# A change to a kernel

A Trainium2 kernel in Tile for eight cores. Each change is traced through the code before it is run; then its result is given, and at the end why.

## The inputs

From the reference program:

~~~python
D_MODEL = 2048
BATCH = 1
SEQ = 512
DEPTH = 2
CHUNK = 64
EPS = 1e-6
NEG = -1e30
CONV_K = 4
HD_A = 128
W_A = D_MODEL // 2
H_A = W_A // HD_A
LOOKBACK = 8
BAND = (LOOKBACK + 1) * CHUNK
REL_MAX = 256
H_B = 4
W_B = D_MODEL // 2
HD_B = W_B // H_B
FORGET_BIAS = 3.0
W_C = D_MODEL // 2
N_BLK_C = 8
BLK_C = W_C // N_BLK_C
C_RG = 8.0
HD_D = 128
W_D = D_MODEL // 2
H_D = W_D // HD_D
EV_SIZES = (W_A, W_A, W_A, W_A, W_B, W_B, W_B, W_B, W_B, 2 * H_B)
OD_SIZES = (W_C, W_C, W_D, W_D, W_D, W_D, H_D, H_D)
EV_IN = sum(EV_SIZES)
OD_IN = sum(OD_SIZES)
W_EV = W_A + W_B
W_OD = W_C + W_D
N_EVEN = (DEPTH + 1) // 2
N_ODD = DEPTH // 2
kernel_name = "hybrid_chunkattn_mlstm_rglru_gdn"
~~~

The reference program's inputs, by name, type and shape, before any split over the cores:

~~~text
x: bfloat16 [1, 512, 2048]
ev_norm: bfloat16 [1, 2048]
ev_w_in: bfloat16 [1, 2048, 9224]
ev_if_bias: bfloat16 [1, 8]
ev_qn_gain: bfloat16 [1, 128]
ev_kn_gain: bfloat16 [1, 128]
ev_rel_bias: bfloat16 [1, 8, 513]
ev_w_out: bfloat16 [1, 2048, 2048]
od_norm: bfloat16 [1, 2048]
od_w_in: bfloat16 [1, 2048, 6160]
od_conv_c_w: bfloat16 [1, 4, 1024]
od_conv_c_b: bfloat16 [1, 1024]
od_gate_w: bfloat16 [1, 8, 128, 256]
od_gate_b: bfloat16 [1, 2048]
od_lambda: bfloat16 [1, 1024]
od_conv_d_w: bfloat16 [1, 4, 3072]
od_a_log: bfloat16 [1, 8]
od_dt_bias: bfloat16 [1, 8]
od_onorm: bfloat16 [1, 128]
od_w_out: bfloat16 [1, 2048, 2048]
~~~

## The kernel

This version passes the check below. Parts that the changes do not touch are left out, as marked.

~~~python
import math
import ml_dtypes
import numpy as np
import concourse.bass as bass
from concourse import mybir
F32 = mybir.dt.float32
BF = mybir.dt.bfloat16
HF = mybir.dt.float16
ACT = mybir.ActivationFunctionType
OP = mybir.AluOpType
AX = mybir.AxisListType
ALL = ("core_a", "core_b", "hbm")
GROUPS = [list(range(8))]
S = 512
D = 2048
EPS = 1e-6
NEG = -1e30
BLOCKS = [(0, 256), (256, 256)]
def input_shard_spec():
    return {
        "ev_rel_bias": (None, ALL, None),
        "ev_w_out": (None, None, ALL),
# ... lines 23 to 31 left out
def _tables():
    i = np.arange(128)
    s, t = i[:, None], i[None, :]
    tabs = [
        (s == t),
        np.ones((128, 128)),
        (s <= t),
        (s + t == 127),
        np.where(s <= t, 0.0, NEG),
        np.where(t < s, 0.0, NEG),
    ]
    strip = np.zeros((128, 512))
    q, c = i[:, None], np.arange(512)[None, :]
    strip[(c >= 448) & (q < 64)] = NEG
    tabs.append(strip)
    for l in range(7):
        b = 1 << l
# ... lines 49 to 54 left out
def kernel(tc, ins, outs):
    nc = tc.nc
    V, A, G, T = nc.vector, nc.scalar, nc.gpsimd, nc.tensor
    out = outs[0]
    x = ins["x"]
    w1 = ins["ev_w_in"]
    w2 = ins["od_w_in"]
    import contextlib
    with contextlib.ExitStack() as es:
        P = es.enter_context(tc.tile_pool(name="pers", bufs=1))
        l1 = contextlib.ExitStack()
        PJ = es.enter_context(tc.tile_pool(name="pj", bufs=2, space=bass.MemoryType.PSUM))
        PSL = [l1.enter_context(tc.tile_pool(name="pa1", bufs=3, space=bass.MemoryType.PSUM)),
               l1.enter_context(tc.tile_pool(name="pb1", bufs=3, space=bass.MemoryType.PSUM))]
        cur = {"P": l1.enter_context(tc.tile_pool(name="l1p", bufs=1)), "W": l1.enter_context(tc.tile_pool(name="l1w", bufs=2))}
        shared = {"w2f": "xt", "wo2": "wqb", "w2z": "wq"}
        layer1 = {"zrow", "qln", "wka", "wkb", "wv", "wza", "wob", "wzb", "xT", "qhT", "khT", "va", "vb", "kbT", "qbT", "sza", "szb", "Mbc",
                  "strip", "dgx0", "dgx1", "dgx2", "dgx3", "xs", "vecs", "gcols", "gcol", "att0", "att1", "mls0", "mls1"}
        single = {"junk", "junk2", "rel_row", "relq", "rqT"}
        def pers(name, shape, dt=BF):
            pool = cur["P"] if name in layer1 else P
            return pool.tile(shape, dt, name=name, tag=shared.get(name, name))
        def wk(tag, shape, dt=BF, bufs=None):
            return cur["W"].tile(shape, dt, name=tag, tag=tag, bufs=1 if tag in single else bufs)
        def pj():
            return PJ.tile([128, 512], F32, name="pjt", tag="pjt")
        def pa(dt=F32):
            return PSL[0].tile([128, 512 if dt == F32 else 1024], dt, name="pat", tag="pat")
        def pb(dt=F32):
            return PSL[1].tile([128, 512 if dt == F32 else 1024], dt, name="pbt", tag="pbt")
        sp = nc.sync.partition_id()
        gp_ = nc.gpsimd.partition_id()
        A.preload_act_table_set("natural_log_exp_and_others")
        def const_col(name, val, n=1):
            t = pers(name, [128, n], F32)
            V.memset(t[:], val)
            return t
        c_eps = const_col("c_eps", EPS)
        c_lnq = const_col("c_lnq", -0.5 * math.log(128.0))
        c_one = const_col("c_one", 1.0)
        zrow = pers("zrow", [128, S], F32)
        V.memset(zrow[:], 0.0)
        tabs_np = _tables()
        tabs_d = nc.inline_tensor(tabs_np, name="tabs")
        ntab = tabs_np.shape[1]
        tabs = pers("tabs", [128, ntab])
        nc.sync.dma_start(out=tabs[:, 0:256], in_=tabs_d[:, 0:256])
        NV = 25
        gcols = pers("gcols", [16, 128])
        vecs = pers("vecs", [NV, 128])
        nc.scalar.dma_start(out=gcols[:], in_=ins["ev_norm"][0].rearrange("(k p) -> k p", p=128))
        rel_d = nc.dram_tensor("rel_scratch", [1, 768], BF)
        nc.gpsimd.dma_start(out=rel_d[:, 0:513], in_=ins["ev_rel_bias"][0])
        nc.gpsimd.dma_start(out=rel_d[:, 513:768].rearrange("a (c o) -> a c o", o=1), in_=ins["ev_rel_bias"][0, 0:1, 512:513].unsqueeze(1).to_broadcast([1, 255, 1]))
        sc_row = pers("sc_row", [1, 32])
        nc.gpsimd.dma_start(out=vecs[2:3, :], in_=ins["ev_qn_gain"][:, :])
        nc.gpsimd.dma_start(out=vecs[3:4, :], in_=ins["ev_kn_gain"][:, :])
        nc.gpsimd.dma_start(out=sc_row[0:1, 0:8], in_=ins["ev_if_bias"][0:1, :])
        nc.gpsimd.dma_start(out=sc_row[0:1, 8:9], in_=ins["od_a_log"][0:1, 0:1])
        nc.gpsimd.dma_start(out=sc_row[0:1, 9:10], in_=ins["od_dt_bias"][0:1, 0:1])
        relq = wk("relq", [128, 512])
        nc.gpsimd.dma_start(out=relq[:], in_=bass.AP(rel_d, 129, [[1, 128], [1, 512]]))
        eye = np.eye(8)
        hot_np = np.concatenate([np.repeat(np.eye(4), 2, axis=0), eye], axis=1)
        hot_d = nc.inline_tensor(hot_np.astype(ml_dtypes.bfloat16), name="onehot")
        nc.gpsimd.dma_start(out=sc_row[0:1, 10:22], in_=hot_d[bass.ds(gp_, 1), :])
        nc.gpsimd.dma_start(out=vecs[0:2, :], in_=ins["od_norm"][0].rearrange("(k p) -> k p", p=128))
        nc.gpsimd.dma_start(out=vecs[4:8, :], in_=ins["od_conv_c_w"][0])
        nc.gpsimd.dma_start(out=vecs[8:9, :], in_=ins["od_conv_c_b"][:, :])
        nc.gpsimd.dma_start(out=vecs[9:10, :], in_=ins["od_gate_b"][0:1, bass.ds(gp_ * 128, 128)])
        nc.gpsimd.dma_start(out=vecs[10:11, :], in_=ins["od_gate_b"][0:1, bass.ds(gp_ * 128 + 1024, 128)])
        nc.gpsimd.dma_start(out=vecs[11:12, :], in_=ins["od_lambda"][:, :])
        for g in range(3):
            nc.gpsimd.dma_start(out=vecs[12 + 4 * g:16 + 4 * g, :], in_=ins["od_conv_d_w"][0, :, bass.ds(gp_ * 128 + 1024 * g, 128)])
        nc.gpsimd.dma_start(out=vecs[24:25, :], in_=ins["od_onorm"][:, :])
        xt = pers("xt", [128, 4, D])
        xv = x[0].rearrange("(n p) d -> p n d", p=128)
        for n in range(4):
            eng = nc.sync if n % 2 == 0 else nc.scalar
            eng.dma_start(out=xt[:, n, :], in_=xv[:, n, :])
        def wload(eng, pid, dst, src, c0, n):
            eng.dma_start(out=dst, in_=src[0, :, bass.ds(c0, n)].rearrange("(k p) c -> p k c", p=128))
        wq = pers("wq", [128, 16, 128])
        wka = pers("wka", [128, 16, 128])
        wv = pers("wv", [128, 16, 264])
        wza = pers("wza", [128, 16, 128])
        wqb = pers("wqb", [128, 16, 256])
        wkb = pers("wkb", [128, 16, 256])
        wob = pers("wob", [128, 16, 128])
        wzb = pers("wzb", [128, 16, 128])
        h2 = sp // 2
        wload(nc.sync, sp, wq[:], w1, sp * 128, 128)
        wload(nc.sync, sp, wka[:], w1, sp * 128 + 1024, 128)
        wload(nc.sync, sp, wv[:, :, 0:128], w1, sp * 128 + 2048, 128)
        wload(nc.sync, sp, wv[:, :, 128:256], w1, sp * 128 + 6144, 128)
        nc.sync.dma_start(out=wv[:, :, 256:264], in_=w1[0, :, 9216:9224].rearrange("(k p) c -> p k c", p=128))
        nc.sync.dma_start(out=tabs[:, 256:1280], in_=tabs_d[:, 256:1280])
        wload(nc.sync, sp, wqb[:], w1, h2 * 256 + 4096, 256)
        wload(nc.sync, sp, wkb[:], w1, h2 * 256 + 5120, 256)
        wload(nc.sync, sp, wza[:], w1, sp * 128 + 3072, 128)
        wload(nc.sync, sp, wob[:], w1, sp * 128 + 7168, 128)
        wload(nc.sync, sp, wzb[:], w1, sp * 128 + 8192, 128)
        xs = pers("xs", [128, 4, 256])
        nc.sync.dma_start(out=xs[:], in_=x[0, :, bass.ds(sp * 256, 256)].rearrange("(n p) c -> p n c", p=128))
        wo1 = pers("wo1", [128, 16, 256])
        nc.sync.dma_start(out=wo1[:], in_=ins["ev_w_out"][0].rearrange("(k p) c -> p k c", p=128))
        w2f = pers("w2f", [128, 16, 5, 128])
        w2z = pers("w2z", [128, 16, 144])
# ... lines 163 to 165 left out
        wload(nc.sync, sp, w2z[:, :, 0:128], w2, sp * 128 + 5120, 128)
        for j, c0 in ((2, 3072), (1, 2048), (3, 4096), (4, 1024)):
            wload(nc.sync, sp, w2f[:, :, j, :], w2, sp * 128 + c0, 128)
        gw = pers("gw", [128, 256])
        nc.sync.dma_start(out=gw[:], in_=ins["od_gate_w"][0, 0])
        wo2 = pers("wo2", [128, 16, 256])
        nc.sync.dma_start(out=wo2[:], in_=ins["od_w_out"][0].rearrange("(k p) c -> p k c", p=128))
        ident = tabs[:, 0:128]
        ones = tabs[:, 128:256]
        J = tabs[:, 384:512]
        m_incl = tabs[:, 512:640]
        m_str = tabs[:, 640:768]
        stripm = tabs[:, 768:1280]
        lvT = [tabs[:, 1280 + 128 * l:1408 + 128 * l] for l in range(7)]
        lv0 = tabs[:, 1280 + 896:1280 + 1024]
        identf = pers("identf", [128, 128], F32)
        onesf = pers("onesf", [128, 128], F32)
        Uf = pers("Uf", [128, 128], F32)
        V.tensor_copy(identf[:], ident)
        V.tensor_copy(onesf[:], ones)
        pv = pa(BF)
        T.transpose(pv[:, 0:16], gcols[:], ident[0:16, 0:16])
        gcol = pers("gcol", [128, 16], F32)
        V.tensor_copy(gcol[:], pv[:, 0:16])
        vc = pers("vc", [128, NV], F32)
        def col(j):
            return vc[:, j - 16:j - 15]
        def rsqrt_cols(name, ss, n, inv):
            r = wk(name, [128, 4], F32)
            A.activation(r[:, 0:n], ss, ACT.Ln, scale=inv, bias=c_eps[:])
            A.activation(r[:, 0:n], r[:, 0:n], ACT.Exp, scale=-0.5)
            return r
        def bcast_cols(dst_psum, cols, n):
            for i in range(n):
                dg = wk("dgf", [128, 128], F32)
                V.tensor_scalar(dg[:], identf[:], cols[:, i:i + 1], None, OP.mult)
                T.matmul(dst_psum[:, i * 128:(i + 1) * 128], lhsT=onesf[:], rhs=dg[:], start=True, stop=True)
        xT = pers("xT", [128, 16, S], HF)
        ssx = pers("ssx", [128, 8], F32)
        ssa = pers("ssa", [128, 4], F32)
        dgx = []
        XA = 1088
        for n in range(4):
            junk = wk("junk", [128, XA])
            A.activation(junk[:], xt[:, n, 0:XA], ACT.Square, accum_out=ssx[:, 2 * n:2 * n + 1])
            junk2 = wk("junk2", [128, D - XA])
            V.tensor_tensor_reduce(junk2[:], xt[:, n, XA:D], xt[:, n, XA:D], 1.0, 0.0, OP.mult, OP.add, ssx[:, 2 * n + 1:2 * n + 2])
            V.tensor_tensor(ssa[:, n:n + 1], ssx[:, 2 * n:2 * n + 1], ssx[:, 2 * n + 1:2 * n + 2], OP.add)
            r = rsqrt_cols("rx", ssa[:, n:n + 1], 1, 1.0 / D)
            dg = pers("dgx%d" % n, [128, 128], HF)
            V.tensor_scalar(dg[:], ident, r[:, 0:1], None, OP.mult)
            dgx.append(dg)
        for k in range(16):
            pt = pa() if k % 2 == 0 else pb()
            for n in range(4):
                T.matmul(pt[:, n * 128:(n + 1) * 128], lhsT=xt[:, n, k * 128:(k + 1) * 128], rhs=dgx[n][:], start=True, stop=True)
            if k % 2 == 0:
                V.tensor_scalar(xT[:, k, :], pt[:], gcol[:, k:k + 1], None, OP.mult)
            else:
                A.activation(xT[:, k, :], pt[:], ACT.Copy, scale=gcol[:, k:k + 1])
        khT = pers("khT", [128, S], HF)
        va = pers("va", [128, 4, 128])
        vb = pers("vb", [128, 4, 129])
# ... lines 229 to 236 left out
        V.memset(hal[:, :, 0:3], 0.0)
        hst = pers("hst", [128, S], F32)
        sbf = [pers("sbf%d" % i, [128, 128]) for i in range(5)]
        def sig_ln(z, n, tag, dt=F32, split=True):
            e = wk(tag, [128, n], F32)
            A.activation(e[:], z, ACT.Exp, scale=-1.0)
            A.activation(e[:], e[:], ACT.Ln, bias=c_one[:])
            return e
        def silu_into(dst, z, n, tag):
            e = sig_ln(z, n, tag)
            A.activation(e[:], e[:], ACT.Exp, scale=-1.0)
            V.tensor_tensor(dst, z, e[:], OP.mult)
        def proj(wt, sel, src, t0, nt):
            p = pj()
            for k in range(16):
                T.matmul(p[:, 0:nt], lhsT=sel(wt, k), rhs=src(k), start=(k == 0), stop=(k == 15))
            return p
        qhT = pers("qhT", [128, S], HF)
        qbT = pers("qbT", [128, 2, S])
        gc = pers("gc", [128, 2, 4], F32)
        ysend = [pers("ysend%d" % b, [128, 2, BLOCKS[b][1]]) for b in range(len(BLOCKS))]
        att = [pers("att%d" % b, [128, BLOCKS[b][1]], F32) for b in range(len(BLOCKS))]
        mls = [pers("mls%d" % b, [128, BLOCKS[b][1]], F32) for b in range(len(BLOCKS))]
        full = lambda k: xT[:, k, :]
        pv = pb(BF)
        T.transpose(pv[:, 0:NV], vecs[:], ident[0:NV, 0:NV])
        V.tensor_copy(vc[:], pv[:, 0:NV])
        psc = pb()
        T.matmul(psc[:, 0:22], lhsT=ones[0:1, :], rhs=sc_row[0:1, 0:22], start=True, stop=True)
        scb = pers("scb", [128, 22], F32)
        V.tensor_copy(scb[:], psc[:, 0:22])
        nexpal = pers("nexpal", [128, 1], F32)
        A.activation(nexpal[:], scb[:, 8:9], ACT.Exp)
        V.tensor_scalar(nexpal[:], nexpal[:], -1.0, None, OP.mult)
        gqs = pers("gqs", [128, 1], F32)
        V.tensor_scalar(gqs[:], col(18), 128.0 ** -0.5, None, OP.mult)
        def qk_norm(wt, dst, gain):
            p = proj(wt, lambda w, k: w[:, k, :], full, 0, S)
            sq = wk("qsq", [128, S])
            A.activation(sq[:], p[:], ACT.Square)
            p2 = pb()
            T.matmul(p2[:], lhsT=ones, rhs=sq[:], start=True, stop=True)
            lg = wk("qln", [128, S], F32)
            A.activation(lg[:], p2[:], ACT.Ln, scale=1.0 / 128, bias=c_eps[:])
            A.activation(lg[:], lg[:], ACT.Exp, scale=-0.5)
            V.scalar_tensor_tensor(dst, p[:], gain, lg[:], OP.mult, OP.mult)
        qk_norm(wq, qhT[:], gqs[:])
        qk_norm(wka, khT[:], col(19))
        for ti in range(4):
            p = pj()
            for k in range(16):
                T.matmul(p[:, 0:264], lhsT=xT[:, k, ti * 128:(ti + 1) * 128], rhs=wv[:, k, :], start=(k == 0), stop=(k == 15))
            A.copy(va[:, ti, :], p[:, 0:128])
            V.tensor_copy(vb[:, ti, 0:128], p[:, 128:256])
            hs = wk("hs", [128, 2, 4], F32)
            V.tensor_tensor(hs[:], p[:, 256:264].rearrange("p (a h) -> p a h", a=2), scb[:, 0:8].rearrange("p (a h) -> p a h", a=2), OP.add)
            V.tensor_tensor(hs[:], hs[:], scb[:, 10:14].unsqueeze(1).to_broadcast([128, 2, 4]), OP.mult)
            V.tensor_reduce(gc[:, :, ti], hs[:], AX.X, OP.add)
        V.tensor_copy(Uf[:], tabs[:, 256:384])
        li, lp = gc[:, 0, :], gc[:, 1, :]
        ab = wk("gab", [128, 3, 4], F32)
        V.scalar_tensor_tensor(ab[:, 0, :], lp, -1.0, lp, OP.mult, OP.max)
        A.activation(ab[:, 1, :], ab[:, 0, :], ACT.Exp, scale=-1.0)
        A.activation(ab[:, 2, :], ab[:, 1, :], ACT.Ln, bias=c_one[:])
        V.scalar_tensor_tensor(lfc[:], lp, 0.0, ab[:, 2, :], OP.min, OP.subtract)
        pF = pb()
        for ti in range(4):
            T.matmul(pF[:, ti:ti + 1], lhsT=Uf[:], rhs=lfc[:, ti:ti + 1], start=True, stop=(ti == 0))
            for j in range(ti):
                T.matmul(pF[:, ti:ti + 1], lhsT=onesf[:], rhs=lfc[:, j:j + 1], start=False, stop=(j == ti - 1))
        V.tensor_copy(fcol[:], pF[:, 0:4])
        V.tensor_tensor(acol[:], li, fcol[:], OP.subtract)
        pac = pb()
        bcast_cols(pac, acol, 4)
        V.tensor_tensor_scan(Mbc[:], pac[:], zrow[:], 0.0, OP.max, OP.add)
        Md = wk("Md", [128, S], F32, bufs=1)
        for i in range(4):
            G.tensor_tensor(Md[:, i * 128:(i + 1) * 128], Mbc[:, i * 128:(i + 1) * 128], m_incl, OP.subtract)
        pM = pb()
        mcol = pers("mcol", [128, 4], F32)
        for i in range(4):
            T.matmul(pM[:, i:i + 1], lhsT=Mbc[0:1, i * 128:(i + 1) * 128], rhs=onesf[0:1, 0:1], start=True, stop=True)
        V.tensor_tensor(mcol[:], pM[:, 0:4], fcol[:], OP.add)
        A.activation(mcol[:], mcol[:], ACT.Exp, scale=-1.0)
        strip = pers("strip", [128, 512])
        ptq = pb(BF)
        for j in range(4):
            T.transpose(ptq[:, j * 128:(j + 1) * 128], relq[:, j * 128:(j + 1) * 128], ident)
        rqT = wk("rqT", [128, 512])
        V.tensor_copy(rqT[:], ptq[:, 0:512])
        pst = pb()
        for j in range(4):
            jj = 3 - j
            T.matmul(pst[:, j * 128:(j + 1) * 128], lhsT=rqT[:, jj * 128:(jj + 1) * 128], rhs=J, start=True, stop=True)
        V.tensor_tensor(strip[:], pst[:], stripm, OP.add)
        lam = col(27)
        sl = pers("sl", [128, 4], F32)
        V.scalar_tensor_tensor(sl[:, 0:1], lam, -1.0, lam, OP.mult, OP.max)
        A.activation(sl[:, 1:2], sl[:, 0:1], ACT.Exp, scale=-1.0)
        A.activation(sl[:, 2:3], sl[:, 1:2], ACT.Ln, bias=c_one[:])
        V.tensor_scalar(sl[:, 3:4], lam, -1.0, 0.0, OP.mult, OP.max)
        u4 = pers("u4", [128, 1], F32)
        n4 = pers("n4", [128, 1], F32)
        V.tensor_tensor(u4[:], sl[:, 2:3], sl[:, 3:4], OP.add)
        V.tensor_scalar(u4[:], u4[:], 8.0, None, OP.mult)
        V.tensor_scalar(n4[:], u4[:], -1.0, None, OP.mult)
        n8 = pers("n8", [128, 1], F32)
        V.tensor_scalar(n8[:], u4[:], -2.0, None, OP.mult)
        dgw = pers("dgw", [128, 16, 128])
        for g in range(4):
            for j in range(4):
                src = 20 + j if g == 0 else 28 + 4 * (g - 1) + j
                V.tensor_scalar(dgw[:, g * 4 + j, :], ident, col(src), None, OP.mult)
        def attention(ti):
            b, i = ti // 2, ti % 2
            nk = (ti + 1) * 128
            psx = pa()
            T.matmul(psx[:, 0:nk], lhsT=qhT[:, ti * 128:(ti + 1) * 128], rhs=khT[:, 0:nk], start=True, stop=False)
            T.matmul(psx[:, 0:nk], lhsT=ident, rhs=strip[:, 512 - nk:512], start=False, stop=True)
            mx = wk("mx", [128, 3], F32)
            V.tensor_reduce(mx[:, 0:1], psx[:, 0:nk], AX.X, OP.max, negate=True)
            pe = wk("pe", [128, 512], HF)
            A.activation(pe[:, 0:nk], psx[:, 0:nk], ACT.Exp, bias=mx[:, 0:1], accum_out=mx[:, 1:2])
            V.reciprocal(mx[:, 2:3], mx[:, 1:2])
            dg = wk("dgs", [128, 128], HF)
            V.tensor_scalar(dg[:], ident, mx[:, 2:3], None, OP.mult)
            pt = pa()
            for j in range(ti + 1):
                T.matmul(pt[:, j * 128:(j + 1) * 128], lhsT=pe[:, j * 128:(j + 1) * 128], rhs=dg[:], start=True, stop=True)
            pT = wk("pT", [128, 512], HF)
            A.copy(pT[:, 0:nk], pt[:, 0:nk])
            po = pa()
            for j in range(ti + 1):
                T.matmul(po[:, 0:128], lhsT=va[:, j, :], rhs=pT[:, j * 128:(j + 1) * 128], start=(j == 0), stop=(j == ti))
            V.tensor_copy(att[b][:, i * 128:(i + 1) * 128], po[:, 0:128])
        def mlstm(b):
            t0, nt = BLOCKS[b]
            nq = nt // 128
            i0 = t0 // 128
            PTs = []
            for j in range(i0 + nq):
                tb = max(0, j * 128 - t0)
                n = nt - tb
                pS = pb()
                for c in range(2):
                    T.matmul(pS[:, 0:n], lhsT=kbT[:, c, j * 128:(j + 1) * 128], rhs=qbT[:, c, t0 + tb:t0 + nt], start=(c == 0), stop=(c == 1))
                Wt = wk("Wt", [128, nt], F32)
                if j >= i0:
                    A.activation(Wt[:, 0:128], Md[:, t0 + tb:t0 + tb + 128], ACT.Exp, scale=-1.0, bias=acol[:, j:j + 1])
                    if n > 128:
                        A.activation(Wt[:, 128:n], Mbc[:, t0 + tb + 128:t0 + nt], ACT.Exp, scale=-1.0, bias=acol[:, j:j + 1])
                else:
                    A.activation(Wt[:, 0:n], Mbc[:, t0 + tb:t0 + nt], ACT.Exp, scale=-1.0, bias=acol[:, j:j + 1])
                PT = wk("PT", [128, nt], bufs=4)
                V.scalar_tensor_tensor(PT[:, 0:n], pS[:, 0:n], 1.0 / 16, Wt[:, 0:n], OP.mult, OP.mult)
                PTs.append((tb, PT))
            phT = pb()
            for i in range(nq):
                ti = i0 + i
                pn = pb()
                for j in range(ti + 1):
                    tb, PT = PTs[j]
                    T.matmul(pn[:, 0:129], lhsT=PT[:, i * 128 - tb:(i + 1) * 128 - tb], rhs=vb[:, j, :], start=(j == 0), stop=(j == ti))
                dn = wk("dn", [128, 2], F32)
                A.activation(dn[:, 0:1], pn[:, 128:129], ACT.Abs)
                V.tensor_tensor(dn[:, 0:1], dn[:, 0:1], mcol[:, ti:ti + 1], OP.max)
                V.reciprocal(dn[:, 1:2], dn[:, 0:1])
                dg = wk("dgm", [128, 128])
                V.tensor_scalar(dg[:], ident, dn[:, 1:2], None, OP.mult)
                nm = wk("nm", [128, 128])
                A.copy(nm[:], pn[:, 0:128])
                T.matmul(phT[:, i * 128:(i + 1) * 128], lhsT=nm[:], rhs=dg[:], start=True, stop=True)
            V.tensor_copy(mls[b][:], phT[:, 0:nt])
        def gates1(b):
            t0, nt = BLOCKS[b]
            src = lambda k: xT[:, k, t0:t0 + nt]
            def zpre(wt, tag):
                p = proj(wt, lambda w, k: w[:, k, :], src, t0, nt)
                z = wk(tag, [128, nt], F32)
                V.tensor_scalar(z[:], p[:, 0:nt], -44.0, None, OP.max)
                return z
            za = zpre(wza, "z0")
            ea = sig_ln(za[:], nt, "z1")
            A.activation(ea[:], ea[:], ACT.Exp, scale=-1.0)
            V.tensor_tensor(za[:], za[:], att[b][:], OP.mult)
            V.tensor_tensor(ysend[b][:, 0, :], za[:], ea[:], OP.mult)
            ob = zpre(wob, "z2")
            eo = sig_ln(ob[:], nt, "z3")
            zb = zpre(wzb, "z4")
            ez = sig_ln(zb[:], nt, "z5")
            V.tensor_tensor(zb[:], zb[:], mls[b][:], OP.mult)
            V.tensor_tensor(eo[:], eo[:], ez[:], OP.add)
            A.activation(eo[:], eo[:], ACT.Exp, scale=-1.0)
            V.tensor_tensor(ysend[b][:, 1, :], zb[:], eo[:], OP.mult)
        for ti in range(4):
            attention(ti)
        for c in range(2):
            p = proj(wqb, lambda w, k: w[:, k, c * 128:(c + 1) * 128], full, 0, S)
            A.copy(qbT[:, c, :], p[:])
        for c in range(2):
            p = proj(wkb, lambda w, k: w[:, k, c * 128:(c + 1) * 128], full, 0, S)
            V.tensor_copy(kbT[:, c, :], p[:])
        mlstm(0)
        mlstm(1)
        def gather(name, src, free, pool, tag, bufs=1):
            dst = pool.tile([128, 8] + free, src.dtype, name=name, tag=tag, bufs=bufs)
            letters = "abc"[:len(free)]
            pat = "R p " + " ".join(letters) + " -> S p R " + " ".join(letters)
            with tc.collective(replica_groups=GROUPS, shared_outs=[dst[:]], sems=1) as cc:
                (recv,) = cc.sems
                inc = cc.remote_dma_broadcast_einops(dst[:], src, remote_sem=recv, repeat=pat)
                cc.wait_inc(recv, inc, acquire=[dst[:]])
            return dst
        def mid(b, yall):
            t0, nt = BLOCKS[b]
            nq = nt // 128
            i0 = t0 // 128
            xsend = pers("xsend%d" % b, [128, 2, nt])
            sqs = []
            for mt in range(2):
                p = pj()
                for i in range(nq):
                    T.matmul(p[:, i * 128:(i + 1) * 128], lhsT=xs[:, i0 + i, mt * 128:(mt + 1) * 128], rhs=ident, start=(i == 0), stop=False)
                for w in range(2):
                    for r in range(8):
                        T.matmul(p[:, 0:nt], lhsT=wo1[:, w * 8 + r, mt * 128:(mt + 1) * 128], rhs=yall[:, r, w, :], start=False, stop=(w == 1 and r == 7))
                V.tensor_scalar(xsend[:, mt, :], p[:, 0:nt], col(16 + mt), None, OP.mult)
                sq = wk("x1sq", [128, nt])
                A.activation(sq[:], p[:, 0:nt], ACT.Square)
                A.copy(x1T[:, mt, t0:t0 + nt], p[:, 0:nt])
                sqs.append(sq)
            pss = pb()
            for i in range(nq):
                for mt in range(2):
                    T.matmul(pss[:, i:i + 1], lhsT=sqs[mt][:, i * 128:(i + 1) * 128], rhs=ones[:, 0:1], start=(mt == 0), stop=(mt == 1))
            sss = pers("sss%d" % b, [128, nq], F32)
            V.tensor_copy(sss[:], pss[:, 0:nq])
# ... lines 474 to 482 left out
        cur["W"] = es.enter_context(tc.tile_pool(name="l2w", bufs=1))
        cur["P"] = cur["W"]
        Q = [es.enter_context(tc.tile_pool(name="qa", bufs=3, space=bass.MemoryType.PSUM)),
             es.enter_context(tc.tile_pool(name="qb", bufs=3, space=bass.MemoryType.PSUM))]
        y2g = [pers("y2g%d" % t, [128, 128]) for t in range(4)]
        y2r = [pers("y2r%d" % b, [128, BLOCKS[b][1]]) for b in range(2)]
        class Odd:
            def __init__(self, b, xall, sall):
                self.b, self.xall, self.sall = b, xall, sall
                self.t0, self.nt = BLOCKS[b]
                self.nq = self.nt // 128
                self.i0 = self.t0 // 128
            def wk(self, tag, shape, dt=BF, bufs=None):
                return wk("%s_%d" % (tag, self.b), shape, dt, bufs)
            def ps(self, dt=F32):
                return Q[self.b].tile([128, 256 if dt == F32 else 512], dt, name="q", tag="q")
            def pj(self):
                return pj()
            def silu(self, pc, name):
                nt = self.nt
                z = self.wk("cz", [128, nt], F32, 2)
                V.tensor_scalar(z[:], pc, -44.0, None, OP.max)
                e = self.wk("cze", [128, nt], F32, 2)
                A.activation(e[:], z[:], ACT.Exp, scale=-1.0)
                A.activation(e[:], e[:], ACT.Ln, bias=c_one[:])
                A.activation(e[:], e[:], ACT.Exp, scale=-1.0)
                r = self.wk(name, [128, nt])
                V.tensor_tensor(r[:], z[:], e[:], OP.mult)
                return r
            def project(self, g):
                xall = self.xall
                return proj(w2f, lambda w, k: w[:, k, g, :], lambda k: xall[:, k // 2, k % 2, :], self.t0, self.nt)
            def conv(self, g, pc):
                t0, nt = self.t0, self.nt
                p = self.project(g)
                V.tensor_tensor(hal[:, g, 3 + t0:3 + t0 + nt], p[:, 0:nt], self.R2[:], OP.mult)
                for j in range(4):
                    T.matmul(pc[:, 0:nt], lhsT=dgw[:, g * 4 + j, :], rhs=hal[:, g, t0 + j:t0 + j + nt], start=(j == 0), stop=(j == 3))
                return pc[:, 0:nt]
            def head(self):
                nq, nt, wk, xall = self.nq, self.nt, self.wk, self.xall
                ss2 = wk("ss2", [128, 4], F32)
                V.tensor_reduce(ss2[:, 0:nq], self.sall[:].rearrange("p r q -> p q r"), AX.X, OP.add)
                r2 = rsqrt_cols("r2_%d" % self.b, ss2[:, 0:nq], nq, 1.0 / D)
                prb = self.ps()
# ... lines 528 to 533 left out
                for i in range(nq):
# ... lines 535 to 537 left out
                    hs = wk("hs", [128, 2, 8], F32)
                    V.tensor_tensor(hs[:], p[:, 128:144].rearrange("p (a h) -> p a h", a=2), scb[:, 14:22].unsqueeze(1).to_broadcast([128, 2, 8]), OP.mult)
                    V.tensor_reduce(ac[:, 0:2, i], hs[:], AX.X, OP.add)
                    zr = wk("zr%d" % i, [128, 128], F32)
                    V.tensor_scalar(zr[:], p[:, 0:128], r2[:, i:i + 1], -44.0, OP.mult, OP.max)
                    silu_into(zs[:, i, :], zr[:], 128, "zre%d_%d" % (i, self.b))
                V.tensor_tensor(ac[:, 0:2, 0:nq], ac[:, 0:2, 0:nq], r2[:, 0:nq].unsqueeze(1).to_broadcast([128, 2, nq]), OP.mult)
                V.tensor_scalar(ac[:, 0, :], ac[:, 0, :], scb[:, 9:10], None, OP.add)
                apre = ac[:, 0, :]
                V.scalar_tensor_tensor(ac[:, 2, :], apre, -1.0, apre, OP.mult, OP.max)
                V.tensor_scalar(ac[:, 3, :], ac[:, 1, :], -44.0, None, OP.max)
                A.activation(ac[:, 2:4, :], ac[:, 2:4, :], ACT.Exp, scale=-1.0)
                A.activation(ac[:, 2:4, :], ac[:, 2:4, :], ACT.Ln, bias=c_one[:])
                self.beta = beta = wk("beta", [128, 4, nq], F32)
                A.activation(beta[:, 0, :], ac[:, 3, :], ACT.Exp, scale=-1.0)
                V.scalar_tensor_tensor(ac[:, 5, :], apre, 0.0, ac[:, 2, :], OP.max, OP.add)
                V.tensor_scalar(ac[:, 6, :], ac[:, 5, :], nexpal[:], None, OP.mult)
                pd = self.ps()
                T.matmul(pd[:, 0:nq], lhsT=Uf[:], rhs=ac[:, 6, :], start=True, stop=True)
                T.matmul(pd[:, nq:2 * nq], lhsT=onesf[:], rhs=ac[:, 6, :], start=True, stop=True)
                self.dc = dc = wk("dc", [128, 6, nq], F32)
                V.tensor_copy(dc[:, 0:2, :], pd[:, 0:2 * nq].rearrange("p (a q) -> p a q", a=2))
                dec, dl = dc[:, 0, :], dc[:, 1, :]
                V.tensor_scalar(dc[:, 2, :], dec, -1.0, None, OP.mult)
                V.tensor_tensor(dc[:, 3, :], dl, dec, OP.subtract)
                A.activation(dc[:, 3, :], dc[:, 3, :], ACT.Exp)
                A.activation(dc[:, 4, :], dl, ACT.Exp)
                A.activation(dc[:, 5, :], dec, ACT.Exp)
                V.tensor_tensor(beta[:, 2, :], beta[:, 0, :], dc[:, 5, :], OP.mult)
                pdb = self.ps()
# ... lines 568 to 572 left out
                for i in range(nq):
                    cs = slice(i * 128, (i + 1) * 128)
                    V.scalar_tensor_tensor(m2[:, cs], pdb[:, cs], -1.0, m_str, OP.mult, OP.add)
                    A.activation(gm[:, cs], m2[:, cs], ACT.Exp, bias=dc[:, 0, i:i + 1])
                self.E = wk("E", [128, nt])
                A.activation(self.E[:], pdb[:, 0:nt], ACT.Exp)
                for i in range(nq):
                    cs = slice(i * 128, (i + 1) * 128)
                    V.tensor_tensor(m1[:, cs], pdb[:, cs], m_incl, OP.add)
                    A.activation(gT[:, cs], m1[:, cs], ACT.Exp, bias=dc[:, 2, i:i + 1])
                self.kT = self.l2(k2, 0.0, "kT")
                pG = self.ps()
                for i in range(nq):
                    cs = slice(i * 128, (i + 1) * 128)
                    T.matmul(pG[:, cs], lhsT=self.kT[:, cs], rhs=self.kT[:, cs], start=True, stop=True)
                self.Am = wk("Am", [128, nt])
                for i in range(nq):
                    cs = slice(i * 128, (i + 1) * 128)
                    V.scalar_tensor_tensor(self.Am[:, cs], pG[:, cs], beta[:, 0, i:i + 1], gm[:, cs], OP.mult, OP.mult)
                pA = self.ps(BF)
                for i in range(nq):
                    cs = slice(i * 128, (i + 1) * 128)
                    T.transpose(pA[:, cs], self.Am[:, cs], ident)
                self.AT = wk("AT", [128, nt])
                V.tensor_copy(self.AT[:], pA[:, 0:nt])
            def l2(self, src, bias, name):
                nt = self.nt
                sq = self.wk(name + "sq", [128, nt])
                V.tensor_tensor(sq[:], src[:], src[:], OP.mult)
                p2 = self.ps()
                T.matmul(p2[:, 0:nt], lhsT=ones, rhs=sq[:], start=True, stop=True)
                lg = self.wk(name + "ln", [128, nt], F32)
                A.activation(lg[:], p2[:, 0:nt], ACT.Ln, bias=c_eps[:])
                A.activation(lg[:], lg[:], ACT.Exp, scale=-0.5, bias=bias)
                d = self.wk(name, [128, nt])
                V.tensor_tensor(d[:], src[:], lg[:], OP.mult)
                return d
            def inverse(self):
                nq, nt, wk = self.nq, self.nt, self.wk
                Am, AT = self.Am, self.AT
                def rep_(m):
                    return m.unsqueeze(1).to_broadcast([128, nq, 128])
                def v3(t):
                    return t[:].rearrange("p (q c) -> p q c", q=nq)
                Tm = wk("Tm", [128, nt], bufs=2)
                TT = wk("TT", [128, nt], bufs=2)
                t_ = wk("tm0", [128, nt])
                V.tensor_tensor(v3(t_), v3(Am), rep_(lv0), OP.mult)
                V.tensor_tensor(v3(Tm), rep_(ident), v3(t_), OP.subtract)
                t_ = wk("tm1", [128, nt])
                V.tensor_tensor(v3(t_), v3(AT), rep_(lvT[0]), OP.mult)
                V.tensor_tensor(v3(TT), rep_(ident), v3(t_), OP.subtract)
                for l in range(1, 7):
                    B = wk("Bl", [128, nt], bufs=3)
                    V.tensor_tensor(v3(B), v3(AT), rep_(lvT[l]), OP.mult)
                    pY = self.ps()
                    for i in range(nq):
                        cs = slice(i * 128, (i + 1) * 128)
                        T.matmul(pY[:, cs], lhsT=B[:, cs], rhs=Tm[:, cs], start=True, stop=True)
                    Y = wk("Y", [128, nt], bufs=2)
                    A.copy(Y[:], pY[:, 0:nt])
                    p2 = self.ps()
                    if l < 6:
                        p1 = self.ps()
                        for i in range(nq):
                            cs = slice(i * 128, (i + 1) * 128)
                            T.matmul(p1[:, cs], lhsT=TT[:, cs], rhs=Y[:, cs], start=True, stop=True)
                    for i in range(nq):
                        cs = slice(i * 128, (i + 1) * 128)
                        T.matmul(p2[:, cs], lhsT=Y[:, cs], rhs=TT[:, cs], start=True, stop=True)
                    if l < 6:
                        Tn = wk("Tm", [128, nt], bufs=2)
# ... lines 645 to 648 left out
                    TT = Tn
                self.TT = TT
            def rest(self):
# ... lines 652 to 657 left out
                G.tensor_tensor(self.qd[:], qT[:], self.E[:], OP.mult)
                pk = self.ps(BF)
                for i in range(nq):
                    T.transpose(pk[:, i * 128:(i + 1) * 128], kT[:, i * 128:(i + 1) * 128], ident)
                self.kb = kb = wk("kb", [128, nt])
                self.kd = kd = wk("kd", [128, nt])
                for i in range(nq):
                    cs = slice(i * 128, (i + 1) * 128)
                    A.activation(kb[:, cs], pk[:, cs], ACT.Copy, scale=beta[:, 2, i:i + 1])
                    A.activation(kd[:, cs], pk[:, cs], ACT.Copy, scale=dc[:, 3, i:i + 1])
                pv_ = self.ps(BF)
                for i in range(nq):
                    T.transpose(pv_[:, i * 128:(i + 1) * 128], v2[:, i * 128:(i + 1) * 128], ident)
                self.vbt = vbt = wk("vbt", [128, nt])
                for i in range(nq):
                    cs = slice(i * 128, (i + 1) * 128)
                    A.activation(vbt[:, cs], pv_[:, cs], ACT.Copy, scale=beta[:, 0, i:i + 1])
                pH = self.ps()
                for i in range(nq):
                    cs = slice(i * 128, (i + 1) * 128)
                    T.matmul(pH[:, cs], lhsT=kT[:, cs], rhs=qT[:, cs], start=True, stop=True)
                self.QK = wk("QK", [128, nt])
                V.tensor_tensor(self.QK[:], pH[:, 0:nt], self.gT[:], OP.mult)
# ... lines 681 to 738 left out
                def gate(j, tag):
                    e = wk(tag, [128, nt], F32)
                    V.tensor_scalar(e[:], pp[:, j * nt:(j + 1) * nt], col(25 + j), -44.0, OP.add, OP.max)
                    A.activation(e[:], e[:], ACT.Exp, scale=-1.0)
                    A.activation(e[:], e[:], ACT.Ln, bias=c_one[:])
                    A.activation(e[:], e[:], ACT.Exp, scale=-1.0)
                    return e
# ... lines 746 to 802 left out
        for ti in range(4):
            final(ti, yr[ti // 2], yg[ti])
~~~

## The check

Each version is built for the chip and then run in the instruction-level simulator with its race detector on. The run must end, and the outputs must be finite and agree with the reference within bounds. A version can fail by a data race, a semaphore race, a deadlock, NaN or inf, wrong values, a read of memory that it has not written, or a refusal by the build. The simulator fills memory that was never written with NaN and refuses most reads of bytes that still belong to an earlier tile. Tile gives a tile its slot at its first write; tiles of one tag take their slots in the order in which the code first writes them, while other ready work may be reordered; a deadlock over slots is found when the kernel is built. The race detector takes semaphore waits and drains, with what follows from them, as order. Queue order serves between TensorE's matmuls and transposes, except in the row-tile case below; on another engine it does not order a compute instruction's write after an earlier compute instruction's read, whatever the distance. It also counts as data races, when nothing orders them, two engines on one PSUM bank and 32-partition quadrant, reads included; two matmuls from different row tiles of one tiling mode into one bank and quadrant; and two Pool instructions in which different Q7 cores both read or both write the same 16 partitions, the cores being counted from each operand's start partition. A wait on an engine's compute instruction covers its earlier compute instructions. Most reads of SBUF or PSUM bytes last written under another tensor's name are refused, padding included.

## Change 1, to the kernel above

~~~diff
--- before.py
+++ after.py
@@ -107,8 +107,9 @@
         nc.gpsimd.dma_start(out=rel_d[:, 0:513], in_=ins["ev_rel_bias"][0])
         nc.gpsimd.dma_start(out=rel_d[:, 513:768].rearrange("a (c o) -> a c o", o=1), in_=ins["ev_rel_bias"][0, 0:1, 512:513].unsqueeze(1).to_broadcast([1, 255, 1]))
         sc_row = pers("sc_row", [1, 32])
-        nc.gpsimd.dma_start(out=vecs[2:3, :], in_=ins["ev_qn_gain"][:, :])
-        nc.gpsimd.dma_start(out=vecs[3:4, :], in_=ins["ev_kn_gain"][:, :])
+        qkg = pers("qkg", [128, 2])
+        nc.gpsimd.dma_start(out=qkg[:, 0:1], in_=ins["ev_qn_gain"].rearrange("a p -> p a"))
+        nc.gpsimd.dma_start(out=qkg[:, 1:2], in_=ins["ev_kn_gain"].rearrange("a p -> p a"))
         nc.gpsimd.dma_start(out=sc_row[0:1, 0:8], in_=ins["ev_if_bias"][0:1, :])
         nc.gpsimd.dma_start(out=sc_row[0:1, 8:9], in_=ins["od_a_log"][0:1, 0:1])
         nc.gpsimd.dma_start(out=sc_row[0:1, 9:10], in_=ins["od_dt_bias"][0:1, 0:1])
@@ -133,7 +134,8 @@
             eng = nc.sync if n % 2 == 0 else nc.scalar
             eng.dma_start(out=xt[:, n, :], in_=xv[:, n, :])
         def wload(eng, pid, dst, src, c0, n):
-            eng.dma_start(out=dst, in_=src[0, :, bass.ds(c0, n)].rearrange("(k p) c -> p k c", p=128))
+            for h in range(4):
+                eng.dma_start(out=dst[:, 4 * h:4 * h + 4, :], in_=src[0, 512 * h:512 * h + 512, bass.ds(c0, n)].rearrange("(k p) c -> p k c", p=128))
         wq = pers("wq", [128, 16, 128])
         wka = pers("wka", [128, 16, 128])
         wv = pers("wv", [128, 16, 264])
@@ -258,18 +260,9 @@
         att = [pers("att%d" % b, [128, BLOCKS[b][1]], F32) for b in range(len(BLOCKS))]
         mls = [pers("mls%d" % b, [128, BLOCKS[b][1]], F32) for b in range(len(BLOCKS))]
         full = lambda k: xT[:, k, :]
-        pv = pb(BF)
-        T.transpose(pv[:, 0:NV], vecs[:], ident[0:NV, 0:NV])
-        V.tensor_copy(vc[:], pv[:, 0:NV])
-        psc = pb()
-        T.matmul(psc[:, 0:22], lhsT=ones[0:1, :], rhs=sc_row[0:1, 0:22], start=True, stop=True)
-        scb = pers("scb", [128, 22], F32)
-        V.tensor_copy(scb[:], psc[:, 0:22])
-        nexpal = pers("nexpal", [128, 1], F32)
-        A.activation(nexpal[:], scb[:, 8:9], ACT.Exp)
-        V.tensor_scalar(nexpal[:], nexpal[:], -1.0, None, OP.mult)
-        gqs = pers("gqs", [128, 1], F32)
-        V.tensor_scalar(gqs[:], col(18), 128.0 ** -0.5, None, OP.mult)
+        gqk = pers("gqk", [128, 2], F32)
+        V.tensor_scalar(gqk[:, 0:1], qkg[:, 0:1], 128.0 ** -0.5, None, OP.mult)
+        V.tensor_copy(gqk[:, 1:2], qkg[:, 1:2])
         def qk_norm(wt, dst, gain):
             p = proj(wt, lambda w, k: w[:, k, :], full, 0, S)
             sq = wk("qsq", [128, S])
@@ -280,8 +273,15 @@
             A.activation(lg[:], p2[:], ACT.Ln, scale=1.0 / 128, bias=c_eps[:])
             A.activation(lg[:], lg[:], ACT.Exp, scale=-0.5)
             V.scalar_tensor_tensor(dst, p[:], gain, lg[:], OP.mult, OP.mult)
-        qk_norm(wq, qhT[:], gqs[:])
-        qk_norm(wka, khT[:], col(19))
+        qk_norm(wq, qhT[:], gqk[:, 0:1])
+        qk_norm(wka, khT[:], gqk[:, 1:2])
+        psc = pb()
+        T.matmul(psc[:, 0:22], lhsT=ones[0:1, :], rhs=sc_row[0:1, 0:22], start=True, stop=True)
+        scb = pers("scb", [128, 22], F32)
+        V.tensor_copy(scb[:], psc[:, 0:22])
+        nexpal = pers("nexpal", [128, 1], F32)
+        A.activation(nexpal[:], scb[:, 8:9], ACT.Exp)
+        V.tensor_scalar(nexpal[:], nexpal[:], -1.0, None, OP.mult)
         for ti in range(4):
             p = pj()
             for k in range(16):
@@ -318,35 +318,6 @@
             T.matmul(pM[:, i:i + 1], lhsT=Mbc[0:1, i * 128:(i + 1) * 128], rhs=onesf[0:1, 0:1], start=True, stop=True)
         V.tensor_tensor(mcol[:], pM[:, 0:4], fcol[:], OP.add)
         A.activation(mcol[:], mcol[:], ACT.Exp, scale=-1.0)
-        strip = pers("strip", [128, 512])
-        ptq = pb(BF)
-        for j in range(4):
-            T.transpose(ptq[:, j * 128:(j + 1) * 128], relq[:, j * 128:(j + 1) * 128], ident)
-        rqT = wk("rqT", [128, 512])
-        V.tensor_copy(rqT[:], ptq[:, 0:512])
-        pst = pb()
-        for j in range(4):
-            jj = 3 - j
-            T.matmul(pst[:, j * 128:(j + 1) * 128], lhsT=rqT[:, jj * 128:(jj + 1) * 128], rhs=J, start=True, stop=True)
-        V.tensor_tensor(strip[:], pst[:], stripm, OP.add)
-        lam = col(27)
-        sl = pers("sl", [128, 4], F32)
-        V.scalar_tensor_tensor(sl[:, 0:1], lam, -1.0, lam, OP.mult, OP.max)
-        A.activation(sl[:, 1:2], sl[:, 0:1], ACT.Exp, scale=-1.0)
-        A.activation(sl[:, 2:3], sl[:, 1:2], ACT.Ln, bias=c_one[:])
-        V.tensor_scalar(sl[:, 3:4], lam, -1.0, 0.0, OP.mult, OP.max)
-        u4 = pers("u4", [128, 1], F32)
-        n4 = pers("n4", [128, 1], F32)
-        V.tensor_tensor(u4[:], sl[:, 2:3], sl[:, 3:4], OP.add)
-        V.tensor_scalar(u4[:], u4[:], 8.0, None, OP.mult)
-        V.tensor_scalar(n4[:], u4[:], -1.0, None, OP.mult)
-        n8 = pers("n8", [128, 1], F32)
-        V.tensor_scalar(n8[:], u4[:], -2.0, None, OP.mult)
-        dgw = pers("dgw", [128, 16, 128])
-        for g in range(4):
-            for j in range(4):
-                src = 20 + j if g == 0 else 28 + 4 * (g - 1) + j
-                V.tensor_scalar(dgw[:, g * 4 + j, :], ident, col(src), None, OP.mult)
         def attention(ti):
             b, i = ti // 2, ti % 2
             nk = (ti + 1) * 128
@@ -428,16 +399,48 @@
             V.tensor_tensor(eo[:], eo[:], ez[:], OP.add)
             A.activation(eo[:], eo[:], ACT.Exp, scale=-1.0)
             V.tensor_tensor(ysend[b][:, 1, :], zb[:], eo[:], OP.mult)
-        for ti in range(4):
-            attention(ti)
         for c in range(2):
             p = proj(wqb, lambda w, k: w[:, k, c * 128:(c + 1) * 128], full, 0, S)
             A.copy(qbT[:, c, :], p[:])
+        strip = pers("strip", [128, 512])
+        ptq = pb(BF)
+        for j in range(4):
+            T.transpose(ptq[:, j * 128:(j + 1) * 128], relq[:, j * 128:(j + 1) * 128], ident)
+        rqT = wk("rqT", [128, 512])
+        V.tensor_copy(rqT[:], ptq[:, 0:512])
+        pst = pb()
+        for j in range(4):
+            jj = 3 - j
+            T.matmul(pst[:, j * 128:(j + 1) * 128], lhsT=rqT[:, jj * 128:(jj + 1) * 128], rhs=J, start=True, stop=True)
+        V.tensor_tensor(strip[:], pst[:], stripm, OP.add)
+        for ti in range(4):
+            attention(ti)
         for c in range(2):
             p = proj(wkb, lambda w, k: w[:, k, c * 128:(c + 1) * 128], full, 0, S)
             V.tensor_copy(kbT[:, c, :], p[:])
         mlstm(0)
         mlstm(1)
+        pv = pb(BF)
+        T.transpose(pv[:, 0:NV], vecs[:], ident[0:NV, 0:NV])
+        V.tensor_copy(vc[:], pv[:, 0:NV])
+        lam = col(27)
+        sl = pers("sl", [128, 4], F32)
+        V.scalar_tensor_tensor(sl[:, 0:1], lam, -1.0, lam, OP.mult, OP.max)
+        A.activation(sl[:, 1:2], sl[:, 0:1], ACT.Exp, scale=-1.0)
+        A.activation(sl[:, 2:3], sl[:, 1:2], ACT.Ln, bias=c_one[:])
+        V.tensor_scalar(sl[:, 3:4], lam, -1.0, 0.0, OP.mult, OP.max)
+        u4 = pers("u4", [128, 1], F32)
+        n4 = pers("n4", [128, 1], F32)
+        V.tensor_tensor(u4[:], sl[:, 2:3], sl[:, 3:4], OP.add)
+        V.tensor_scalar(u4[:], u4[:], 8.0, None, OP.mult)
+        V.tensor_scalar(n4[:], u4[:], -1.0, None, OP.mult)
+        n8 = pers("n8", [128, 1], F32)
+        V.tensor_scalar(n8[:], u4[:], -2.0, None, OP.mult)
+        dgw = pers("dgw", [128, 16, 128])
+        for g in range(4):
+            for j in range(4):
+                src = 20 + j if g == 0 else 28 + 4 * (g - 1) + j
+                V.tensor_scalar(dgw[:, g * 4 + j, :], ident, col(src), None, OP.mult)
         def gather(name, src, free, pool, tag, bufs=1):
             dst = pool.tile([128, 8] + free, src.dtype, name=name, tag=tag, bufs=bufs)
             letters = "abc"[:len(free)]
~~~

### Trace

1. The diff, hunk by hunk.
 - Hunk 1 (`vecs`/`qkg`): removes the DMAs into `vecs[2:3, :]` and `vecs[3:4, :]`; adds `qkg` [128, 2] bf16 and two Pool-queue DMAs into its columns.
 - Hunk 2 (`wload`): one DMA becomes four, over `dst[:, 4h:4h+4, :]` and source rows 512h to 512h+511.
 - Hunk 3: removes the early `vecs` transpose, `scb`, `nexpal` and `gqs`; adds `gqk` [128, 2] F32.
 - Hunk 4: `qk_norm` takes `gqk` columns; the `psc`/`scb`/`nexpal` block follows it.
 - Hunk 5: removes `strip`, `sl`, `u4`, `n4`, `n8` and `dgw` from before `attention`.
 - Hunk 6: the `strip` block goes after the `wqb` projection, and attention after that; the `vecs` transpose and the lambda and `dgw` blocks go after `mlstm(1)`. This moves tiles of tags `pbt` and `pat`.

2. The `qkg` load. `ins["ev_qn_gain"].rearrange("a p -> p a")` turns a [1, 128] shard into [128, 1], and the destination `qkg[:, 0:1]` is [128, 1]. Dim 0 steps one row of the tile, so the partition rule holds. The second DMA fills column 1. Each run is one 2-byte element, 128 descriptors per DMA; the Trainium skill describes such short runs as slow, and this count is far below any stated limit. Both columns are written over all 128 partitions before VectorE reads them.

3. `gqk`. `V.tensor_scalar(gqk[:, 0:1], qkg[:, 0:1], 128.0 ** -0.5, None, OP.mult)` and `V.tensor_copy(gqk[:, 1:2], qkg[:, 1:2])` read bf16 SBUF and write F32 SBUF, legal for VectorE. The values equal the old `gqs` and `col(19)`: the old way passed the same bf16 rows through a transpose into F32. Partition p gets gain p in both versions. `gqk` is then a per-partition scalar in `qk_norm`, as before.

4. `wload` by hand. For h=0: rows 0 to 511, rearranged "(k p) c -> p k c" with p=128, give k=0..3 into slots 0..3. For h=1: rows 512 to 1023 into slots 4..7. For h=3: rows 1536 to 2047 into slots 12..15. The union is 16 slots, 2048 rows, as the single DMA had. Destinations such as `wv[:, :, 128:256]` and `w2f[:, :, j, :]` are three-dimensional, so the slice fits. The four writes are disjoint, and a matmul on slot k depends on its writer through Tile's access history. Closed.

5. Do the shared tags still release? `w2f` takes the slot of `xt`, `w2z` that of `wq`, and `wo2` that of `wqb`. The sync queue holds the `w2f` loads until `xt` is done, and the `w2z` loads until `wq` has been read by the first `qk_norm`. `xs`, `wo1`, `wqb`, `wkb`, `wza`, `wob` and `wzb` are issued earlier on that queue, so no layer-1 matmul needs a DMA queued behind these waits. `wo2` waits for the `wqb` projection, which needs `xT`, `wqb` and PSUM only. No cycle shows in the printed lines.

6. PSUM order. `psc` is now written after the two `p2` tiles of `qk_norm`, and read by one copy. `ptq` and `pst` come after the `wqb` projection; their readers are `rqT` and the `strip` add, neither of which needs a later `pb` tile. In `mlstm(0)` the long-lived `phT` shares three slots with `pn`; each `pn` is released by the copies and the `Abs` that read it. The late `pv` needs one more slot after `phT` of block 1 is copied out. Closed.

7. Readers of moved names. `scb` is first read in the `hs` additions of the `ti` loop, after its copy. `strip` is read by `attention`, now traced after its add. `acol`, `mcol`, `Md` and `Mbc` keep their place. `col(16 + mt)` is read in `mid`, traced after the new `vc` copy; `dgw` and `nexpal` are read in `Odd`. `col(18)` and `col(19)` have no printed reader left.

8. `vecs` itself. Who writes each of its 25 rows?
 - Rows 0 and 1: `od_norm`.
 - Rows 4 to 7: `od_conv_c_w`. Row 8: `od_conv_c_b`.
 - Rows 9 and 10: `od_gate_b`. Row 11: `od_lambda`.
 - Rows 12 to 23: the `g` loop, g=0 giving 12:16, g=1 16:20, g=2 20:24.
 - Row 24: `od_onorm`.
 Rows 2 and 3 had only the two deleted DMAs. The declaration `vecs = pers("vecs", [NV, 128])` is followed by no memset, and `NV` stays 25.

9. Is the gap read? `T.transpose(pv[:, 0:NV], vecs[:], ident[0:NV, 0:NV])` takes partitions 0 to 24 whole, rows 2 and 3 included. `vecs` sits in `l1p` with one slot under its own tag, so no earlier tile of that tag fills the rows. The 2 × 128 bf16 elements are bytes the program has not written before this read, and the simulator fills such bytes with NaN.

10. Does it matter that columns 2 and 3 of `vc` have no consumer? The operand of the transpose contains the rows itself, so the read happens anyway. If the transpose is evaluated as the product the Trainium skill's TensorE page gives (`out = in.T @ identity`), output (m, n) sums `vecs[k, m] * ident[k, n]` over k=0..24; k=2 contributes NaN times 0, which is NaN, to every column. Then `col(16)`, `col(27)` and all `dgw` diagonals become NaN and reach the outputs. If it moves values exactly, NaN still lands in `pv[:, 2:4]`, and `V.tensor_copy(vc[:], pv[:, 0:NV])` reads it. Either way unwritten memory is consumed, on every schedule, because no DMA exists to wait for.

11. Remaining places. SBUF growth is two tiny tiles less one. The lambda block reads `col(27)`, index 11, a written row in itself. The left-out lines stand after the `w2z` declaration and the `vb` tile; the printed writers of `vecs` form a complete list of the other rows, and nothing printed refers to rows 2 and 3 again.

12. Weighing. The new loads, the split weight DMAs and the moved blocks hold up. The full-height transpose of `vecs` reads two rows whose only writers were removed; this is certain and independent of ordering. The forecast is a read of never-written memory at that transpose, with NaN as its visible form if the run is allowed past it.

Verdict before the run: it reads memory that it has not written, or goes out of bounds (chance of passing: 4 in 100).

### Result

The version produced NaN or inf.

~~~text
concourse.bass_interp.WorkerFailure: Worker process crashed during simulation: 1 (exit code 1), 2 (exit code 1), 3 (exit code 1), 4 (exit code 1), 5 (exit code 1), 6 (exit code 1), 7 (exit code 1), 8 (exit code 1)
Worker 1 raised bass_rust.NonfiniteError: pbt_877 has 256 nan elements, 8%
(The other workers' errors are in this exception's `raised`, and on stderr.)
~~~

## Trying a fix

Steps 9 and 10 found it: `pbt_877` is the late `pv`. Its 256 NaN elements are columns 2 and 3 over 128 partitions, 8% of 128 × 25. `vecs` rows 2 and 3 need finite values; one memset before the row loads supplies them.

~~~diff
--- before.py
+++ after.py
@@ -103,4 +103,5 @@
         gcols = pers("gcols", [16, 128])
         vecs = pers("vecs", [NV, 128])
+        V.memset(vecs[:], 0.0)
         nc.scalar.dma_start(out=gcols[:], in_=ins["ev_norm"][0].rearrange("(k p) -> k p", p=128))
         rel_d = nc.dram_tensor("rel_scratch", [1, 768], BF)
~~~

The memset starts at partition 0 and covers all 25 rows; the row DMAs overwrite 23 and Tile makes each wait for it. Rows 2 and 3 stay zero, so `vc` is finite and its unused columns 2 and 3 do no harm. No tile or byte is added. The remaining risk is a second fault after this transpose, in `mid`, `Odd` or a left-out line; the moved blocks give no sign of one. Chance of passing: 88 in 100.

The patched version passed the check.

The run confirms that the memset removes the NaN and that nothing else fails the check; it was not run on a chip. The patch cures the fault: all 25 rows are defined before the transpose. It gives up only a little freedom, since the row DMAs now wait for VectorE. That columns 2 and 3 are "unused" holds for the printed lines. Two other mends would also define every row: restoring the two row DMAs, or renumbering the rows so that `vecs` and `NV` have only 23. Neither was run, and no run tested the moved blocks alone.

## Why change 1 failed

The deciding rule starts from the check: memory never written is filled with NaN; a transpose carries it into its output, and an instruction that then reads that output, here `V.tensor_copy(vc[:], pv[:, 0:NV])`, reads its operand whole, whether or not every column of its result has a consumer. Before the change the DMAs into `vecs[2:3, :]` and `vecs[3:4, :]` protected the same full-height transpose.

On a chip only the checker objects: rows 2 and 3 would hold stale bytes, carried into two columns of `vc` that no printed line reads. The Trainium skill says a transpose writes the input dtype uncast; not run.

The trace in hindsight. The cause was right. Step 8 decided it by listing the writers of the rows of `vecs` and finding none left for 2 and 3; step 9 tied the gap to the transpose. Step 7 is false in a detail: `scb` is first read by `A.activation(nexpal[:], scb[:, 8:9], ACT.Exp)`, before the `hs` additions, though still after its copy, so nothing turns on it. Step 11 also misplaces the left-out lines: some stand in `input_shard_spec` and `_tables`, before the `w2z` declaration.

Step 10 left two branches open. The result settles it for the second: NaN did not spread "to every column", and the diagonals of `dgw` were not shown to be NaN. Step 12 expected a read of never-written memory with NaN "as its visible form"; NaN is what was reported, in the transpose's own output.

Step 11 rested partly on left-out lines for other writers of `vecs`; the message settles that doubt. The patched version passed, so this fault hid no second one that the check finds.

To carry over. When a change moves some rows of a packed staging tile to another tile, list the writers of every remaining row and check whether a whole-tile read, such as a transpose, still covers the abandoned ones.
